# A change to a kernel

A Trainium2 kernel in Tile. Each change is traced through the code before it is run; then its result is given, and at the end why.

## The inputs

From the reference program:

~~~python
D_MODEL = 1024
BATCH = 1
SEQ = 128
DEPTH = 2
DEC_BATCH = 1
DEC_SEQ = 1024
PAST_LEN = 128
GRID_W = 64
EPS = 1e-6
ROPE_BASE = 10000.0
BLOCK = 128
NEG_INF = -1e30
D_RNN = 1024
RNN_BLOCKS = 8
RNN_BW = D_RNN // RNN_BLOCKS
CONV_W = 4
CONV_LEFT = (CONV_W - 1) // 2
LRU_C = 8.0
MLA_HEADS = 8
MLA_NOPE = 64
MLA_ROPE = 32
MLA_V = 64
Q_LORA = 384
KV_LORA = 256
MLA_WIDTH = MLA_HEADS * MLA_V
SWA_HEADS = 8
SWA_KV_HEADS = 2
SWA_GROUPS = SWA_HEADS // SWA_KV_HEADS
SWA_HD = 64
WINDOW = 128
SWA_WIDTH = SWA_HEADS * SWA_HD
N_BRANCH = 3
D_IN = (2 * D_RNN + Q_LORA + KV_LORA + MLA_ROPE + MLA_WIDTH
        + SWA_HEADS * SWA_HD + 2 * SWA_KV_HEADS * SWA_HD + SWA_WIDTH + N_BRANCH * D_MODEL)
kernel_name = "hybrid_flow_backbone_step"
~~~

The reference program's inputs, by name, type and shape:

~~~text
x_prompt: float32 [1, 128, 1024]
x_sample: float32 [1, 1024, 1024]
cache_mla_ckv: float32 [1, 2, 128, 256]
cache_mla_krope: float32 [1, 2, 128, 32]
cache_swa_k: float32 [1, 2, 128, 2, 64]
cache_swa_v: float32 [1, 2, 128, 2, 64]
state_rglru: float32 [1, 2, 2, 1024]
c: float32 [1, 1024]
c_ctx: float32 [1024]
w_mod: float32 [2, 1024, 3072]
b_mod: float32 [2, 3072]
g_norm: float32 [2, 1024]
w_in: float32 [2, 1024, 7584]
conv_w: float32 [2, 4, 1024]
conv_b: float32 [2, 1024]
lru_wa: float32 [2, 2, 8, 128, 128]
lru_ba: float32 [2, 2, 1024]
lru_wi: float32 [2, 2, 8, 128, 128]
lru_bi: float32 [2, 2, 1024]
lru_lam: float32 [2, 2, 1024]
mla_q_norm: float32 [2, 384]
mla_w_uq: float32 [2, 384, 768]
mla_kv_norm: float32 [2, 256]
mla_w_ukv: float32 [2, 256, 1024]
swa_sink: float32 [2, 8]
w_br_rnn: float32 [2, 1024, 1024]
w_br_mla: float32 [2, 512, 1024]
w_br_swa: float32 [2, 512, 1024]
w_out: float32 [2, 1024, 1024]
final_norm: float32 [1024]
~~~

## The kernel

This version passes the check below. Parts that the changes do not touch are left out, as marked.

~~~python
from contextlib import ExitStack
import numpy as np
import concourse.bass as bass
import concourse.tile as tile
from concourse import mybir
from concourse.masks import make_identity
F32 = mybir.dt.float32
F32R = mybir.dt.float32r
ACT = mybir.ActivationFunctionType
ALU = mybir.AluOpType
AX = mybir.AxisListType
PSUM = bass.MemoryType.PSUM
DRAM = bass.MemoryType.DRAM
P = 128
D = 1024
KT = 8
T = 1152
NL = 1024
NT = 9
CH = 384
NCH = 3
# ... lines 22 to 27 left out
R_QN, R_KN, R_SINK, R_N = 0, 384, 640, 648
# ... lines 29 to 35 left out
def _backbone(ctx, tc, nc, a, depth):
    def pool(name, bufs=1, side="left", space=None, stack=ctx):
        kw = {} if space is None else {"space": space}
        if space is None:
            kw["side"] = side
        return stack.enter_context(tc.tile_pool(name=name, bufs=bufs, reuse_waits="tile", **kw))
# ... lines 42 to 44 left out
    psd = pool("psd", bufs=2, space=PSUM)
    def f(x):
        return x.bitcast(F32)
    def split(hi, lo, src, hi_eng="act", lo_eng="dve"):
        if hi_eng == "act":
            nc.scalar.copy(out=hi, in_=src)
        elif hi_eng == "dve":
            nc.vector.tensor_copy(out=hi, in_=src)
        else:
            nc.gpsimd.tensor_copy(out=hi, in_=src)
        eng = nc.vector if lo_eng == "dve" else nc.gpsimd
        eng.tensor_tensor(out=lo, in0=src, in1=f(hi), op=ALU.subtract)
    def wload(src, nk, n, nm, lo_eng="pool", fp=None):
        raw = wp.tile([P, 8, P], F32, tag="wr", name=f"wr_{nm}")
        wq, t = (wp, "w") if fp is None else (fp, "f")
        hi = wq.tile([P, 8, P], F32R, tag=t + "h", name=f"wh_{nm}")
        lo = wq.tile([P, 8, P], F32R, tag=t + "l", name=f"wl_{nm}")
        def view(t):
            return t.rearrange("p k n -> p (k n)")[:, 0:nk * n].rearrange("p (k n) -> p k n", k=nk)
        raw, hi, lo = view(raw), view(hi), view(lo)
        nc.sync.dma_start(out=raw, in_=src)
        split(hi, lo, raw, "act", lo_eng)
        return hi, lo
# ... lines 68 to 74 left out
    ident = base.tile([P, P], F32, name="ident")
    make_identity(nc, ident)
    ident_r = base.tile([P, P], F32R, name="ident_r")
# ... lines 78 to 90 left out
    mask = base.tile([P, 2, P], F32R, name="mask")
# ... lines 92 to 103 left out
    def prepare(l, fp=None):
        sv = base.tile([P, V_N], F32, tag="sv", name=f"sv{l}", bufs=2)
# ... lines 106 to 111 left out
        def unit(c, q):
            def setup():
                st["w"] = wload(a["w_mod"][l, c, q], 2, 512, f"wm{l}_{c}_{q}", "dve" if fp is None and q % 2 else "pool", fp)
                return st["w"]
            def piece(w):
                wh, wl = w
                if q == 0:
                    st["ps"] = psd.tile([P, 512], F32, tag="d", name=f"mod{l}_{c}")
                ps = st["ps"]
                for k in range(2):
                    kk = 2 * q + k
# ... lines 123 to 133 left out
                nc.vector.tensor_tensor(
                    out=mo[:, :, 0:2], in0=mo[:, :, 0:2],
                    in1=sv[:, V_BMOD + 4 * c:V_BMOD + 4 * c + 4].unsqueeze(2).to_broadcast([P, 4, 2]), op=ALU.add)
                nc.vector.tensor_tensor(out=mod[:, 4 * c:4 * c + 4], in0=mo[:, :, 0:2], in1=mo[:, :, 2:4], op=ALU.add)
                if c == 3:
                    nc.vector.scalar_tensor_tensor(
                        out=ga, in0=mod[:, 8:16, :], scalar=1.0,
                        in1=sv[:, V_G:V_G + 8].unsqueeze(2).to_broadcast([P, 8, 2]), op0=ALU.add, op1=ALU.mult)
            return setup, [piece]
        def decay():
            lam = sv[:, V_LAM:V_LAM + 16]
            na = base.tile([P, 16], F32, tag="sp", name=f"na{l}", bufs=6)
            nc.vector.scalar_tensor_tensor(out=na, in0=lam, scalar=-1.0, in1=lam, op0=ALU.mult, op1=ALU.min)
            ex = base.tile([P, 16], F32, tag="sp", name=f"ex{l}", bufs=6)
            nc.gpsimd.tensor_tensor(out=ex, in0=e_t, in1=na, op=ALU.pow)
            den = base.tile([P, 16], F32, tag="sp", name=f"den{l}", bufs=6)
            nc.vector.tensor_scalar(out=den, in0=ex, scalar1=2.0, scalar2=None, op0=ALU.add)
            nc.vector.reciprocal(out=den, in_=den)
            s = base.tile([P, 16], F32, tag="sp", name=f"s{l}", bufs=6)
            nc.vector.tensor_tensor(out=s, in0=ex, in1=den, op=ALU.mult)
            s2 = base.tile([P, 16], F32, tag="sp", name=f"s2{l}", bufs=6)
            nc.vector.tensor_tensor(out=s2, in0=s, in1=s, op=ALU.mult)
            acc = base.tile([P, 16], F32, tag="sp", name=f"acc{l}", bufs=6)
            nc.vector.memset(acc, 1.0 / 17.0)
            for n in (15, 13, 11, 9, 7, 5, 3, 1):
                nc.vector.tensor_tensor(out=acc, in0=acc, in1=s2, op=ALU.mult)
                nc.vector.tensor_scalar(out=acc, in0=acc, scalar1=1.0 / n, scalar2=None, op0=ALU.add)
            nc.vector.tensor_tensor(out=acc, in0=acc, in1=s, op=ALU.mult)
            ng = base.tile([P, 16], F32, tag="sp", name=f"ng{l}", bufs=6)
            nc.vector.tensor_scalar(out=ng, in0=lam, scalar1=-4.0, scalar2=0.0, op0=ALU.mult, op1=ALU.max)
# ... lines 164 to 169 stand in the diff
        return ((0, NL - 2 * CH, 0), (NL - 2 * CH, CH, 1))
    def rstd_of(sp, pp, ptag, xt, nm):
        acc = sp.tile([P, CH], F32, tag="ssa", name=f"ssa{nm}")
        for k in range(KT):
            if k == 0:
                nc.scalar.activation(out=acc, in_=xt[:, 0], func=ACT.Square)
                continue
            sq = sp.tile([P, CH], F32, tag="sq", name=f"sq{nm}_{k}", bufs=2)
            nc.scalar.activation(out=sq, in_=xt[:, k], func=ACT.Square)
            nc.vector.tensor_tensor(out=acc, in0=acc, in1=sq, op=ALU.add)
        ps = pp.tile([P, 512], F32, tag=ptag, name=f"ss{nm}")
        r3 = sp.tile([P, 3], F32, tag="r3", name=f"r3{nm}", bufs=2)
        for i in range(3):
            nc.tensor.matmul(ps[:, i:i + 1], acc[:, i * P:(i + 1) * P], ones[:, 0:1], start=True, stop=True)
        nc.vector.tensor_scalar(out=r3, in0=ps[:, 0:3], scalar1=1.0 / D, scalar2=EPS, op0=ALU.mult, op1=ALU.add)
        nc.gpsimd.tensor_tensor(out=r3, in0=r3, in1=mhalf.to_broadcast([P, 3]), op=ALU.pow)
        dg = sp.tile([P, 3, P], F32, tag="dg", name=f"dg{nm}")
        for i in range(3):
            nc.vector.tensor_scalar(out=dg[:, i], in0=ident, scalar1=r3[:, i:i + 1], scalar2=None, op0=ALU.mult)
        ps = pp.tile([P, 512], F32, tag=ptag, name=f"rb{nm}")
        for i in range(3):
            nc.tensor.matmul(ps[:, i * P:(i + 1) * P], ones, dg[:, i], start=True, stop=True)
        rs = sp.tile([P, CH], F32, tag="rs", name=f"rs{nm}")
        nc.scalar.copy(out=rs, in_=ps[:, 0:CH])
        return rs
    def make_h(sp, pp, ptag, hp, xt, c, L, nm):
        rs = rstd_of(sp, pp, ptag, xt, nm)
        hh = hp.tile([P, KT, CH], F32R, tag=f"h{c}", name=f"hh{nm}")
        hl = hp.tile([P, KT, CH], F32R, tag=f"l{c}", name=f"hl{nm}")
        for k in range(KT):
            ht = sp.tile([P, CH], F32, tag="ht", name=f"ht{nm}_{k}", bufs=2)
            nc.vector.tensor_tensor(out=ht, in0=xt[:, k], in1=rs, op=ALU.mult)
# ... lines 202 to 207 left out
    for setup, pieces in mod_units:
# ... lines 209 to 213 left out
    with tc.tile_pool(name="init", bufs=2, reuse_waits="tile") as sp:
# ... lines 215 to 218 left out
    for l in range(depth):
        sv = L["sv"]
# ... lines 221 to 223 left out
        gs_d = dr.tile([P, 4, T], F32, name=f"gs{l}")
        sg_d = [dr.tile([P, T], F32, name=f"sg{l}_{m}") for m in range(24)]
        u_d = [dr.tile([P, T], F32, name=f"u{l}_{m}") for m in range(8)]
# ... lines 227 to 229 left out
        qs_d = dr.tile([NT, P, 512], F32, name=f"qs{l}")
        kv_d = dr.tile([NT, P, 256], F32, name=f"kv{l}")
        ym_d = [dr.tile([P, T], F32, name=f"ym{l}_{m}") for m in range(4)]
        ys_d = dr.tile([P, 4, T], F32, name=f"ys{l}")
# ... lines 234 to 238 left out
        def in_unit(tag, m, evac, fp=None):
            def setup():
                return wload(a["w_fm"][l, m], KT, P, f"in{l}_{m}", fp=fp)
            def piece(c, w):
                wh, wl = w
                ps = psr.tile([P, 512], F32, tag=tag, name=f"in{l}_{m}_{c}")
                mm3(ps[:, 0:CH], [((wh[:, k], wl[:, k]), hchunk(k, c)) for k in range(KT)])
                evac(c, ps[:, 0:CH])
            return setup, [lambda w, c=c: piece(c, w) for c in range(NCH)]
        with ExitStack() as rst:
# ... lines 249 to 340 left out
                def setup():
                    wh = tp.tile([P, KT, 384], F32R, tag="twh", name=f"twh{l}_{gi}")
                    wl = tp.tile([P, KT, 384], F32R, tag="twl", name=f"twl{l}_{gi}")
                    for q in range(4):
                        raw = wp.tile([P, 8, P], F32, tag="wr", name=f"twr{l}_{gi}_{q}")
                        raw = raw.rearrange("p a b -> p (a b)")[:, 0:2 * n].rearrange("p (k n) -> p k n", k=2)
                        nc.sync.dma_start(out=raw, in_=a["w_tm"][l, :, 2 * q:2 * q + 2, off:off + n])
                        split(wh[:, 2 * q:2 * q + 2, 0:n], wl[:, 2 * q:2 * q + 2, 0:n], raw, "act", "pool")
                    return wh, wl
                def piece(t, w):
                    wh, wl = w
                    ps = psr.tile([P, 512], F32, tag="b", name=f"tm{l}_{gi}_{t}")
                    mm3(ps[:, 0:n], [(htok(k, t), (wh[:, k, 0:n], wl[:, k, 0:n])) for k in range(KT)])
                    evac(t, ps[:, 0:n])
                return setup, [lambda w, t=t: piece(t, w) for t in range(NT)]
            def rms_row(ps, n, off, out, nm):
                ss = ep.tile([P, 1], F32, tag="ss", name=f"ss{nm}")
# ... lines 358 to 375 left out
            def rope_rows(ps, nb, t, ct, st, out, nm):
                b3 = ps.rearrange("p (b e) -> p b e", e=64)
                o3 = out.rearrange("p (b e) -> p b e", e=64)
                tmp = ep.tile([P, 256], F32, tag="rt", name=f"rt{nm}")
# ... lines 380 to 398 left out
            def ev_kv(t, ps):
                o = ep.tile([P, 384], F32, tag="eo", name=f"okv{l}_{t}")
                if t < 8:
                    rope_rows(ps[:, 0:128], 2, t, 0, 1, o[:, 0:128], f"k{l}_{t}")
                    nc.scalar.copy(out=o[:, 128:256], in_=ps[:, 128:256])
                else:
                    nc.scalar.copy(out=o[:, 0:256], in_=ps)
                    nc.sync.dma_start(out=a["o_k"][l], in_=o[:, 0:128])
                    nc.sync.dma_start(out=a["o_v"][l], in_=o[:, 128:256])
                nc.sync.dma_start(out=kv_d[t], in_=o[:, 0:256])
            def ev_silu(dst):
                def go(c, ps):
# ... lines 411 to 413 left out
                    nc.sync.dma_start(out=dst[:, c * CH:(c + 1) * CH], in_=o)
                return go
            def ev_sig(dst):
                def go(c, ps):
                    o = ep.tile([P, 384], F32, tag="eo", name="osg")
                    nc.scalar.activation(out=o, in_=ps, func=ACT.Sigmoid)
                    nc.sync.dma_start(out=dst[:, c * CH:(c + 1) * CH], in_=o)
                return go
            tms = (ev_cq, ev_ck, ev_qs(0), ev_qs(1), ev_kv)
            Ln, mod_units, decay = prepare(l + 1, fp) if l + 1 < depth else (None, [], None)
            if decay:
                decay()
            fill = []
            for i in range(5):
                fill.append(tm_unit(i, tms[i]))
                if i < 4:
                    fill.append(in_unit("b", 16 + i, ev_silu(gm_d[i]), fp))
                    fill.append(in_unit("b", 20 + i, ev_silu(gs_d[:, i]), fp))
# ... lines 432 to 447 stand in the diff
                for ft in range(8):
                    for i in range(18):
                        next(R)
                        for _ in range(RF[i]):
                            next(F, None)
                for _ in F:
                    pass
# ... lines 455 to 479 stand in the diff
            yp = pool(f"yrp{l}", stack=mst)
            sp = pool(f"yrs{l}", bufs=3, stack=mst)
            ps6 = pool(f"ps6{l}", bufs=4, space=PSUM, stack=mst)
            ys = []
            for k in range(8):
                raw = sp.tile([P, T], F32, tag="yraw", name=f"yraw{l}_{k}", bufs=2)
                nc.sync.dma_start(out=raw, in_=yr_d[k])
                yh = yp.tile([P, T], F32R, tag=f"yh{k}", name=f"yh{l}_{k}")
# ... lines 488 to 494 stand in the diff
            nc.sync.dma_start(out=krt, in_=a["rope_k"])
            cqh = mp.tile([P, 3, T], F32R, name=f"cqh{l}")
            cql = mp.tile([P, 3, T], F32R, name=f"cql{l}")
            ckh = mp.tile([P, 2, 1280], F32R, name=f"ckh{l}")
            ckl = mp.tile([P, 2, 1280], F32R, name=f"ckl{l}")
            def tr_group(n, dst_h, dst_l, srcs, nm):
                ps = psd.tile([P, 512], F32, tag="d", name=f"tr{nm}")
                for i, s in enumerate(srcs):
                    nc.tensor.transpose(ps[:, i * P:(i + 1) * P], s, ident)
                w = len(srcs) * P
                nc.scalar.copy(out=dst_h, in_=ps[:, 0:w])
                nc.vector.tensor_tensor(out=dst_l, in0=ps[:, 0:w], in1=f(dst_h), op=ALU.subtract)
            for g0 in range(0, NT, 3):
                raws = []
                for t in range(g0, g0 + 3):
                    r = mprep.tile([P, 384], F32, tag="rcq", name=f"rcq{l}_{t}", bufs=3)
                    nc.sync.dma_start(out=r, in_=cq_d[t])
                    raws.append(r)
# ... lines 513 to 515 left out
            for g0 in range(0, 10, 2):
                raws = []
                for t in range(g0, g0 + 2):
                    r = mprep.tile([P, 384], F32, tag="rcq", name=f"rck{l}_{t}", bufs=3)
                    src = ck_d[t] if t < 8 else (a["c_ckv"][l] if t == 8 else ck_d[8])
                    nc.sync.dma_start(out=r[:, 0:256], in_=src)
                    raws.append(r)
# ... lines 523 to 538 left out
            KK = []
            for d in range(3):
                KK.append((mp.tile([P, 1280], F32R, name=f"kh{l}_{d}"), mp.tile([P, 1280], F32R, name=f"kl{l}_{d}")))
            for g0 in range(0, 10, 2):
# ... lines 543 to 545 left out
                cs = slice(g0 * P, (g0 + 2) * P)
                for d in range(3):
                    rs = slice(64, 128) if d == 0 else slice(0, 64)
# ... lines 549 to 563 left out
            def gen_k(p):
                wh, wl = wload(a["w_uk"][l, p], 2, P, f"uk{l}_{p}")
                def piece(c0, c1):
                    ps = psd.tile([P, 512], F32, tag="d", name=f"k{l}_{p}_{c0}")
                    n = c1 - c0
                    mm3(ps[:, 0:n], [((wh[:, k], wl[:, k]), (ckh[:, k, c0:c1], ckl[:, k, c0:c1])) for k in range(2)])
                    for d in range(2):
                        rs = slice(64 * d, 64 * d + 64)
                        kh, kl = kk_of(2 * p + d)
                        nc.scalar.copy(out=kh[rs, c0:c1], in_=ps[rs, 0:n])
                        nc.vector.tensor_tensor(out=kl[rs, c0:c1], in0=ps[rs, 0:n], in1=f(kh[rs, c0:c1]), op=ALU.subtract)
# ... lines 575 to 580 left out
                def piece(c):
                    cs = slice(c * CH, (c + 1) * CH)
                    ps = psd.tile([P, 512], F32, tag="d", name=f"q{l}_{h}_{c}")
                    mm3(ps[:, 0:CH], [((wh[:, k], wl[:, k]), (cqh[:, k, cs], cql[:, k, cs])) for k in range(3)])
                    qf = mq.tile([P, CH], F32, tag="qf", name=f"qf{l}_{h}_{c}")
                    nc.vector.tensor_tensor(out=qf, in0=ps[:, 0:CH], in1=tab[:, h % 2, cs], op=ALU.mult)
                    split(qh[:, cs], ql[:, cs], qf, "act", "pool")
# ... lines 588 to 591 left out
                def piece(t):
                    ps = psd.tile([P, 512], F32, tag="d", name=f"v{l}_{g}_{t}")
                    cs = slice(t * P, (t + 1) * P)
                    mm3(ps[:, 0:256], [((ckh[:, k, cs], ckl[:, k, cs]), (wh[:, k], wl[:, k])) for k in range(2)])
                    v = mq.tile([P, 4, P], F32R, tag="v", name=f"v{l}_{g}_{t}", bufs=11)
                    p4 = ps[:, 0:256].rearrange("p (h e) -> p h e", e=64)
                    for d in range(2):
                        ho = 64 * d
                        nc.scalar.copy(out=v[:, d::2, ho:ho + 64], in_=p4[:, d::2, :])
                    for d in range(2):
                        ho, lo = 64 * d, 64 * (1 - d)
                        nc.vector.tensor_tensor(out=v[:, d::2, lo:lo + 64], in0=p4[:, d::2, :],
                                                in1=f(v[:, d::2, ho:ho + 64]), op=ALU.subtract)
                    st["V", g][t] = v
# ... lines 606 to 611 left out
                    pts.append(mq.tile([P, P], F32, tag="pc", name=f"pc{l}_{h}"))
# ... lines 613 to 617 left out
                mxs = [mq.tile([P, 8], F32, tag="mx", name=f"mx{l}_{h}_{pr}_{i}", bufs=6) for i in range(3)]
# ... lines 619 to 658 left out
            def attend_pieces(u):
                h, pr = u
                V = st["V", h // 4]
                pts = st.pop(("p", u))
                n = 384 if pr == 3 else 256
                nm = f"{l}_{h}_{pr}"
                cs = slice(pr * 256, pr * 256 + n)
                d = h % 2
                rs, ro = slice(64 * d, 64 * d + 64), slice(64 - 64 * d, 128 - 64 * d)
                parts = {}
                def tr(j):
                    ps = psd.tile([P, 512], F32, tag="d", name=f"pt{nm}_{j}")
                    w = 0
                    for k in (2 * j, 2 * j + 1):
                        for q in range(2):
                            if k < 9:
                                nc.tensor.transpose(ps[:, w:w + P], pts[q][:, k * P:(k + 1) * P], ident)
                                w += P
                    if j == 4 and pr == 3:
                        nc.tensor.transpose(ps[:, w:w + P], pts[2], ident)
                        w += P
                    ph = mq.tile([P, 512], F32R, tag="ph", name=f"ph{nm}_{j}", bufs=4)
                    pl = mq.tile([P, 512], F32R, tag="pl", name=f"pl{nm}_{j}", bufs=4)
                    nc.scalar.copy(out=ph[:, 0:w], in_=ps[:, 0:w])
                    nc.vector.tensor_tensor(out=pl[:, 0:w], in0=ps[:, 0:w], in1=f(ph[:, 0:w]), op=ALU.subtract)
                    parts[j] = (ph, pl)
                def pv(j):
                    if j == 0:
                        parts["O"] = pso.tile([P, 512], F32, tag="o", name=f"o{nm}")
                    O = parts["O"]
# ... lines 689 to 698 left out
                    tmp = mq.tile([P, CH], F32, tag="ot", name=f"ot{nm}", bufs=1)
                    gt = mq.tile([P, CH], F32, tag="gt", name=f"gt{nm}")
                    nc.sync.dma_start(out=gt[rs, 0:n], in_=gm_d[h // 2][rs, cs])
                    nc.scalar.copy(out=tmp[rs, 0:n], in_=O[ro, 0:n])
                    yt = mq.tile([P, CH], F32, tag="y", name=f"y{nm}", bufs=1)
                    nc.vector.tensor_tensor(out=yt[rs, 0:n], in0=O[rs, 0:n], in1=tmp[rs, 0:n], op=ALU.add)
                    nc.gpsimd.tensor_tensor(out=yt[rs, 0:n], in0=yt[rs, 0:n], in1=gt[rs, 0:n], op=ALU.mult)
                    nc.sync.dma_start(out=ym_d[h // 2][rs, cs], in_=yt[rs, 0:n])
                return [lambda j=j: tr(j) for j in range(5)], [lambda j=j: pv(j) for j in range(5)]
            units = [(h, pr) for h in range(8) for pr in range(4)]
            with tc.manual_schedule(engines={mybir.EngineType.PE}):
                for pc in gen_k(0) + gen_q(0) + gen_v(0):
                    pc()
                for pc in soft_pieces(units[0])[0]:
                    pc()
                extra, tail = [], []
                for i, u in enumerate(units):
                    h, pr = u
                    S, C = soft_pieces(units[i + 1]) if i + 1 < len(units) else ([], [])
                    if pr == 0 and h < 7:
                        q = gen_q(h + 1)
                        k = gen_k((h + 1) // 2) if h % 2 else []
                        extra = [[q[j]] + k[j:j + 1] for j in range(3)]
                    E = extra.pop(0) if extra else []
                    E = C + E
                    W = gen_v(1) if u == (3, 3) else []
                    Tp, Vp = attend_pieces(u)
                    order = (S[0:2] + tail[0:1] + S[2:3] + tail[1:2] + Tp[0:1] + S[3:4] + Tp[1:2] + S[4:5] + Vp[0:1] + W[0:2] +
                             Tp[2:3] + S[5:6] + Vp[1:2] + W[2:4] + Tp[3:4] + E[0:1] + Vp[2:3] + W[4:6] + E[1:2] + Tp[4:5] + E[2:])
                    tail = Vp[3:]
                    if W or i + 1 == len(units):
                        order += tail + W[6:]
                        tail = []
                    for pc in order:
# ... lines 733 to 884 stand in the diff
        UH = [hp.tile([P, KT, CH], F32R, tag=f"h{c}", name=f"uh{l}_{c}") for c in range(NCH)]
        UL = [hp.tile([P, KT, CH], F32R, tag=f"l{c}", name=f"ul{l}_{c}") for c in range(NCH)]
        ps6 = pool(f"psf{l}", bufs=6, space=PSUM, stack=fst)
        with ExitStack() as wst:
            ysp = pool(f"ysp{l}", stack=wst)
            sp = pool(f"sws{l}", bufs=3, stack=wst)
            ysw = []
            for k in range(4):
                raw = sp.tile([P, T], F32, tag="yraw", name=f"ysraw{l}_{k}", bufs=2)
                nc.sync.dma_start(out=raw, in_=ys_d[:, k, :])
                yh = ysp.tile([P, T], F32R, name=f"ysh{l}_{k}")
                yl = ysp.tile([P, T], F32R, name=f"ysl{l}_{k}")
                split(yh, yl, raw, "act", "pool")
# ... lines 898 to 904 stand in the diff
        fp = pool(f"fp{l}", stack=fst)
        H2 = [None] * NCH
        for chunks in ((0, 1), (2,)):
            xn = {c: fp.tile([P, KT, CH], F32, tag="xn", name=f"xn{l}_{c}", bufs=2) for c in chunks}
            for m in range(KT):
                wh, wl = wload(a["w_out"][l, m], KT, P, f"wo{l}_{m}_{chunks[0]}")
                for c in chunks:
                    cs = slice(c * CH, (c + 1) * CH)
                    xo = fp.tile([P, CH], F32, tag="xo", name=f"xo{l}_{m}_{c}", bufs=3)
                    nc.sync.dma_start(out=xo, in_=xsrc[:, m, cs])
                    ps = ps6.tile([P, 512], F32, tag="f", name=f"wo{l}_{m}_{c}")
                    mm3(ps[:, 0:CH], [((wh[:, k], wl[:, k]), (UH[c][:, k], UL[c][:, k])) for k in range(KT)])
                    for s0, s1, w in segs(c):
                        nc.vector.scalar_tensor_tensor(out=xn[c][:, m, s0:s1], in0=ps[:, s0:s1],
                                                       scalar=L["mod"][:, 16 + m, w:w + 1], in1=xo[:, s0:s1],
                                                       op0=ALU.mult, op1=ALU.add)
                    if not last:
                        nc.sync.dma_start(out=xdr[:, m, cs], in_=xn[c][:, m])
            for c in chunks:
                if not last:
                    H2[c] = make_h(fp, ps6, "f", hp, xn[c], c, Ln, f"h{l}_{c}")
                else:
                    rs = rstd_of(fp, ps6, "f", xn[c], f"y{c}")
                    for k in range(KT):
                        nc.vector.scalar_tensor_tensor(out=xn[c][:, k], in0=xn[c][:, k], scalar=fn[:, k:k + 1], in1=rs,
                                                       op0=ALU.mult, op1=ALU.mult)
                        nc.sync.dma_start(out=a["o_y"][:, k, c * CH:(c + 1) * CH], in_=xn[c][:, k])
# ... lines 932 to 935 left out
        L = Ln
    nc.sync.dma_start(out=a["o_rg"], in_=rg)
def _tables():
    def tables(rot):
        rows = NL // 64
# ... lines 941 to 950 left out
    cs, ss = tables(64)
# ... lines 952 to 965 left out
    mask = np.stack([lowm, upm], axis=1)
# ... lines 967 to 980 left out
        lead, kk, n = w.shape[:-2], w.shape[-2] // P, w.shape[-1] // P
# ... lines 982 to 1006 left out
    sv = np.zeros((dep, P, V_N), np.float32)
# ... lines 1008 to 1014 left out
    rows = np.concatenate([i["mla_q_norm"], i["mla_kv_norm"], i["swa_sink"]], axis=1)
# ... lines 1016 to 1046 left out
~~~

## The check

Each version is built for the chip and then run in the instruction-level simulator with its race detector on. The run must end, and the outputs must be finite and agree with the reference within bounds. A version can fail by a data race, a semaphore race, a deadlock, NaN or inf, wrong values, a read of memory that it has not written, or a refusal by the build. The simulator fills memory that was never written with NaN and refuses most reads of bytes that still belong to an earlier tile. Tile gives a tile its slot at its first write; tiles of one tag take their slots in the order in which the code first writes them, while other ready work may be reordered; a deadlock over slots is found when the kernel is built.

## Change 1, to the kernel above

~~~diff
--- before.py
+++ after.py
@@ -164,6 +164,16 @@
             nc.vector.scalar_tensor_tensor(out=s4, in0=acc, scalar=8.0, in1=ng, op0=ALU.mult, op1=ALU.add)
             nc.vector.tensor_scalar(out=m8, in0=s4, scalar1=-2.0, scalar2=None, op0=ALU.mult)
         return {"sv": sv, "mod": mod, "ga": ga, "s4": s4, "m8": m8}, [unit(c, q) for c in range(6) for q in range(4)], decay
+    def stream(units):
+        w = units[0][0]()
+        for i, (_, pieces) in enumerate(units):
+            nxt = None
+            for j, pc in enumerate(pieces):
+                if j == 0 and i + 1 < len(units):
+                    nxt = units[i + 1][0]()
+                pc(w)
+                yield
+            w = nxt
     def segs(c):
         if c < 2:
             return ((0, CH, 0),)
@@ -432,16 +442,6 @@
             for m in range(24):
                 fill.append(in_unit("b", 24 + m, ev_sig(sg_d[m]), fp))
                 fill += mod_units[m:m + 1]
-            def stream(units):
-                w = units[0][0]()
-                for i, (_, pieces) in enumerate(units):
-                    nxt = None
-                    for j, pc in enumerate(pieces):
-                        if j == 0 and i + 1 < len(units):
-                            nxt = units[i + 1][0]()
-                        pc(w)
-                        yield
-                    w = nxt
             F = stream(fill)
             R = stream([u for ft in range(8) for u in rnn_units(ft)])
             with tc.manual_schedule(engines={mybir.EngineType.PE}):
@@ -455,25 +455,38 @@
                 for _ in R:
                     pass
         hst.close()
-        def merge(pp, tag, sp, name, nk, wsrc, ys, br, first, store):
-            for m in range(8):
-                wh, wl = wload(wsrc[m], nk, P, f"{name}{l}_{m}")
-                for c in range(NCH):
+        def merge(pp, tag, sp, name, nk, wsrc, ys, br, first, whole, store):
+            def unit(m):
+                r = {}
+                def setup():
+                    return wload(wsrc[m], nk, P, f"{name}{l}_{m}")
+                def load(tag, src, c):
+                    if not whole:
+                        t = sp.tile([P, CH], F32, tag=tag, name=f"{tag}{name}{l}_{m}_{c}")
+                        nc.sync.dma_start(out=t, in_=src[:, c * CH:(c + 1) * CH])
+                        return t
+                    if c == 0:
+                        r[tag] = sp.tile([P, T], F32, tag=tag, name=f"{tag}{name}{l}_{m}", bufs=2)
+                        nc.sync.dma_start(out=r[tag], in_=src)
+                    return r[tag][:, c * CH:(c + 1) * CH]
+                def piece(c, w):
+                    wh, wl = w
                     cs = slice(c * CH, (c + 1) * CH)
-                    sg = sp.tile([P, CH], F32, tag="msg", name=f"msg{name}{l}_{m}_{c}")
-                    nc.sync.dma_start(out=sg, in_=sg_d[8 * br + m][:, cs])
-                    uo = None
-                    if not first:
-                        uo = sp.tile([P, CH], F32, tag="muo", name=f"muo{name}{l}_{m}_{c}")
-                        nc.sync.dma_start(out=uo, in_=u_d[m][:, cs])
+                    sg = load("msg", sg_d[8 * br + m], c)
+                    uo = None if first else load("muo", u_d[m], c)
                     ps = pp.tile([P, 512], F32, tag=tag, name=f"mg{name}{l}_{m}_{c}")
                     mm3(ps[:, 0:CH], [((wh[:, k], wl[:, k]), (ys[k][0][:, cs], ys[k][1][:, cs])) for k in range(nk)])
                     nc.vector.tensor_tensor(out=sg, in0=ps[:, 0:CH], in1=sg, op=ALU.mult)
                     if not first:
                         nc.gpsimd.tensor_tensor(out=sg, in0=sg, in1=uo, op=ALU.add)
-                    store(m, c, cs, sg)
-        def store_u(m, c, cs, sg):
-            nc.sync.dma_start(out=u_d[m][:, cs], in_=sg)
+                    if store is not None:
+                        store(m, c, cs, sg)
+                    elif not whole:
+                        nc.sync.dma_start(out=u_d[m][:, cs], in_=sg)
+                    elif c == NCH - 1:
+                        nc.sync.dma_start(out=u_d[m], in_=r["msg"])
+                return setup, [lambda w, c=c: piece(c, w) for c in range(NCH)]
+            return stream([unit(m) for m in range(8)])
         with ExitStack() as ast:
             mp = pool(f"mla{l}", side="right", stack=ast)
             mst = ExitStack()
@@ -488,7 +501,8 @@
                 yl = yp.tile([P, T], F32R, tag=f"yl{k}", name=f"yl{l}_{k}")
                 split(yh, yl, raw, "act", "dve")
                 ys.append((yh, yl))
-            merge(ps6, "b", sp, "rnn", 8, a["w_br_rnn"][l], ys, 0, True, store_u)
+            for _ in merge(ps6, "b", sp, "rnn", 8, a["w_br_rnn"][l], ys, 0, True, False, None):
+                pass
             pst = ExitStack()
             mprep = pool(f"mprep{l}", bufs=2, side="right", stack=pst)
             krt = mprep.tile([P, 8, 2, 32], F32, name=f"krt{l}", bufs=1)
@@ -733,152 +747,195 @@
                         pc()
         with ExitStack() as sst:
             ymp = pool(f"ymp{l}", side="right", stack=sst)
-            sp = pool(f"mgs{l}", bufs=3, side="right", stack=sst)
-            with ExitStack() as qst:
-                swp = pool(f"swa{l}", stack=qst)
-                sq = pool(f"swaq{l}", bufs=2, stack=qst)
-                psw = pool(f"psw{l}", bufs=1, space=PSUM, stack=qst)
-                QT = [swp.tile([P, T], F32R, name=f"qt{l}_{h}") for h in range(8)]
-                KH = [swp.tile([P, 1280], F32R, name=f"skh{l}_{g}") for g in range(2)]
-                KL = [swp.tile([P, 1280], F32R, name=f"skl{l}_{g}") for g in range(2)]
-                VV = swp.tile([P, 10, 2, P], F32R, name=f"sv{l}")
-                snk = swp.tile([P, 8], F32, name=f"snk{l}")
-                nc.sync.dma_start(out=snk, in_=a["rows"][l][:, R_SINK:R_SINK + 8])
-                for t in range(10):
-                    kk = sq.tile([P, 2, 2, 64], F32, tag="kk", name=f"kk{l}_{t}")
-                    vv = sq.tile([P, 2, 64], F32, tag="vv", name=f"vv{l}_{t}")
-                    if t == 8:
-                        ks, vs = a["c_k"][l], a["c_v"][l]
+            sp = pool(f"mgs{l}", bufs=2, side="right", stack=sst)
+            swp = pool(f"swa{l}", stack=sst)
+            sq = pool(f"swaq{l}", bufs=2, stack=sst)
+            psw = pool(f"psw{l}", bufs=2, space=PSUM, stack=sst)
+            KH = [swp.tile([P, 1280], F32R, name=f"skh{l}_{g}") for g in range(2)]
+            KL = [swp.tile([P, 1280], F32R, name=f"skl{l}_{g}") for g in range(2)]
+            VV = swp.tile([P, 10, 2, P], F32R, name=f"sv{l}")
+            snk = swp.tile([P, 8], F32, name=f"snk{l}")
+            qt, soft = {}, {}
+            def kv_src(t):
+                if t == 8:
+                    return a["c_k"][l], a["c_v"][l]
+                s = kv_d[min(t, 8)]
+                return s[:, 0:P], s[:, P:2 * P]
+            def q_load(t):
+                qr = sq.tile([P, 8, 2, 64], F32, tag="qr", name=f"qr{l}_{t}")
+                for i in range(2):
+                    nc.sync.dma_start(out=qr[:, :, i, :], in_=qs_d[t].rearrange("p (h e) -> p h e", e=64))
+                qt["raw", t] = qr
+            def k_load(t0):
+                kk = sq.tile([P, 2, 2, 2, 64], F32, tag="kk", name=f"kk{l}_{t0}")
+                for t in (t0, t0 + 1):
+                    for i in range(2):
+                        nc.sync.dma_start(out=kk[:, t - t0, :, i, :], in_=kv_src(t)[0].rearrange("p (g e) -> p g e", g=2))
+                qt["k", t0] = kk
+            def v_load():
+                vr = sq.tile([P, 10, P], F32, tag="vr", name=f"vr{l}", bufs=1)
+                nc.sync.dma_start(out=vr[:, 0:8], in_=kv_d[0:8].rearrange("t p e -> p t e")[:, :, P:2 * P])
+                for t in (8, 9):
+                    nc.sync.dma_start(out=vr[:, t], in_=kv_src(t)[1])
+                for g in range(2):
+                    nc.scalar.copy(out=VV[:, :, g, 64 * g:64 * g + 64], in_=vr[:, :, 64 * g:64 * g + 64])
+                for g in range(2):
+                    nc.vector.tensor_tensor(out=VV[:, :, g, 64 - 64 * g:128 - 64 * g], in0=vr[:, :, 64 * g:64 * g + 64],
+                                            in1=f(VV[:, :, g, 64 * g:64 * g + 64]), op=ALU.subtract)
+            def k_prep(t0):
+                kk = qt.pop(("k", t0))
+                ps = psd.tile([P, 512], F32, tag="d", name=f"skt{l}_{t0}")
+                for g in range(2):
+                    for i in range(2):
+                        o = (2 * g + i) * P
+                        nc.tensor.transpose(ps[:, o:o + P], kk[:, i, g].rearrange("p a e -> p (a e)"), ident)
+                cs = slice(t0 * P, (t0 + 2) * P)
+                for g in range(2):
+                    nc.scalar.copy(out=KH[g][:, cs], in_=ps[:, 256 * g:256 * g + 256])
+                for g in range(2):
+                    nc.vector.tensor_tensor(out=KL[g][0:64, cs], in0=ps[0:64, 256 * g:256 * g + 256], in1=f(KH[g][0:64, cs]),
+                                            op=ALU.subtract)
+            def q_prep(t, g):
+                qr = qt["raw", t]
+                q = sq.tile([P, 512], F32R, tag="qt", name=f"qt{l}_{t}_{g}", bufs=5)
+                ps = psd.tile([P, 512], F32, tag="d", name=f"sqt{l}_{t}_{g}")
+                for i in range(4):
+                    nc.tensor.transpose(ps[:, i * P:(i + 1) * P], qr[:, 4 * g + i].rearrange("p a e -> p (a e)"), ident)
+                nc.scalar.copy(out=q, in_=ps)
+                nc.vector.tensor_tensor(out=q[64:128], in0=ps[64:128], in1=f(q[64:128]), op=ALU.subtract)
+                qt[t, g] = q
+            def blocks_of(n):
+                return [b for b in (n - 1, n, n + 1) if 0 <= b < 8] + [8] if n < 8 else [9]
+            def s_soft(n, g):
+                blocks = blocks_of(n)
+                w = len(blocks) * P
+                mx = sq.tile([P, 4, 4], F32, tag="mx", name=f"smx{l}_{n}_{g}", bufs=4)
+                pts = []
+                soft[n, g] = pts
+                runs = []
+                for i, b in enumerate(blocks):
+                    if runs and runs[-1][1] + runs[-1][2] == b:
+                        runs[-1][2] += 1
                     else:
-                        s = kv_d[t if t < 8 else 8]
-                        ks, vs = s[:, 0:128], s[:, 128:256]
-                    nc.sync.dma_start(out=kk[:, :, 0, :], in_=ks.rearrange("p (g e) -> p g e", g=2))
-                    nc.sync.dma_start(out=vv, in_=vs.rearrange("p (g e) -> p g e", g=2))
-                    nc.gpsimd.tensor_copy(out=kk[:, :, 1, :], in_=kk[:, :, 0, :])
-                    for g in range(2):
-                        ps = psd.tile([P, 512], F32, tag="d", name=f"skt{l}_{t}_{g}")
-                        nc.tensor.transpose(ps[:, 0:P], kk[:, g].rearrange("p a e -> p (a e)"), ident)
-                        cs = slice(t * P, (t + 1) * P)
-                        nc.scalar.copy(out=KH[g][:, cs], in_=ps[:, 0:P])
-                        nc.vector.tensor_tensor(out=KL[g][0:64, cs], in0=ps[0:64, 0:P], in1=f(KH[g][0:64, cs]), op=ALU.subtract)
-                        ho, lo = 64 * g, 64 - 64 * g
-                        nc.scalar.copy(out=VV[:, t, g, ho:ho + 64], in_=vv[:, g])
-                        nc.vector.tensor_tensor(out=VV[:, t, g, lo:lo + 64], in0=vv[:, g], in1=f(VV[:, t, g, ho:ho + 64]), op=ALU.subtract)
-                for t in range(NT):
-                    qr = sq.tile([P, 8, 2, 64], F32, tag="qr", name=f"qr{l}_{t}", bufs=1)
-                    nc.sync.dma_start(out=qr[:, :, 0, :], in_=qs_d[t].rearrange("p (h e) -> p h e", e=64))
-                    nc.gpsimd.tensor_copy(out=qr[:, :, 1, :], in_=qr[:, :, 0, :])
-                    for h0 in range(0, 8, 4):
-                        ps = psd.tile([P, 512], F32, tag="d", name=f"sqt{l}_{t}_{h0}")
+                        runs.append([i, b, 1])
+                def head(j):
+                    h = 4 * g + j
+                    S = psw.tile([P, 512], F32, tag="s", name=f"ss{l}_{n}_{h}", bufs=3)
+                    q = qt[n, g][:, j * P:(j + 1) * P]
+                    for i, b, cnt in runs:
+                        o = S[:, i * P:(i + cnt) * P]
+                        ks = slice(b * P, (b + cnt) * P)
+                        msk = [(ii, blocks[ii]) for ii in range(i, i + cnt)
+                               if n < 8 and blocks[ii] < 8 and abs(blocks[ii] - n) == 1]
+                        nc.tensor.matmul(o, q, KH[g][:, ks], start=True, stop=False)
+                        nc.tensor.matmul(o, q[0:64], KL[g][0:64, ks], start=False, stop=not msk)
+                        for z, (ii, bb) in enumerate(msk):
+                            nc.tensor.matmul(S[:, ii * P:(ii + 1) * P], ident_r, mask[:, 0 if bb == n - 1 else 1, :],
+                                             start=False, stop=z == len(msk) - 1)
+                    nc.vector.tensor_reduce(out=mx[:, 0, j:j + 1], in_=S[:, 0:w], axis=AX.X, op=ALU.max)
+                    nc.vector.tensor_scalar(out=mx[:, 0, j:j + 1], in0=mx[:, 0, j:j + 1], scalar1=snk[:, h:h + 1],
+                                            scalar2=-1.0, op0=ALU.max, op1=ALU.mult)
+                    pt = sq.tile([P, 512], F32, tag="pt", name=f"spt{l}_{n}_{h}", bufs=12)
+                    nc.scalar.activation(out=pt[:, 0:w], in_=S[:, 0:w], func=ACT.Exp, bias=mx[:, 0, j:j + 1],
+                                         accum_out=mx[:, 1, j:j + 1])
+                    pts.append(pt)
+                    if j == 3:
+                        nc.vector.tensor_tensor(out=mx[:, 2], in0=snk[:, 4 * g:4 * g + 4], in1=mx[:, 0], op=ALU.add)
+                        nc.scalar.activation(out=mx[:, 2], in_=mx[:, 2], func=ACT.Exp)
+                        nc.vector.tensor_tensor(out=mx[:, 1], in0=mx[:, 1], in1=mx[:, 2], op=ALU.add)
+                        nc.vector.reciprocal(out=mx[:, 3], in_=mx[:, 1])
                         for i in range(4):
-                            nc.tensor.transpose(ps[:, i * P:(i + 1) * P], qr[:, h0 + i].rearrange("p a e -> p (a e)"), ident)
-                        cs = slice(t * P, (t + 1) * P)
-                        for i in range(4):
-                            q = QT[h0 + i]
-                            pv = ps[:, i * P:(i + 1) * P]
-                            nc.scalar.copy(out=q[:, cs], in_=pv)
-                            nc.vector.tensor_tensor(out=q[64:128, cs], in0=pv[64:128], in1=f(q[64:128, cs]), op=ALU.subtract)
-                def blocks_of(n):
-                    return [b for b in (n - 1, n, n + 1) if 0 <= b < 8] + [8] if n < 8 else [9]
-                sst2 = {}
-                def s_soft(n, g):
-                    blocks = blocks_of(n)
-                    w = len(blocks) * P
-                    mx = sq.tile([P, 4, 4], F32, tag="mx", name=f"smx{l}_{n}_{g}", bufs=4)
-                    pts = []
-                    sst2[n, g] = pts
-                    runs = []
-                    for i, b in enumerate(blocks):
-                        if runs and runs[-1][1] + runs[-1][2] == b:
-                            runs[-1][2] += 1
-                        else:
-                            runs.append([i, b, 1])
-                    def head(j):
-                        h = 4 * g + j
-                        S = psw.tile([P, 512], F32, tag="s", name=f"ss{l}_{n}_{h}", bufs=3)
-                        q = QT[h][:, n * P:(n + 1) * P]
-                        for i, b, cnt in runs:
-                            o = S[:, i * P:(i + cnt) * P]
-                            ks = slice(b * P, (b + cnt) * P)
-                            msk = [(ii, blocks[ii]) for ii in range(i, i + cnt)
-                                   if n < 8 and blocks[ii] < 8 and abs(blocks[ii] - n) == 1]
-                            nc.tensor.matmul(o, q, KH[g][:, ks], start=True, stop=False)
-                            nc.tensor.matmul(o, q[0:64], KL[g][0:64, ks], start=False, stop=not msk)
-                            for z, (ii, bb) in enumerate(msk):
-                                nc.tensor.matmul(S[:, ii * P:(ii + 1) * P], ident_r, mask[:, 0 if bb == n - 1 else 1, :],
-                                                 start=False, stop=z == len(msk) - 1)
-                        nc.vector.tensor_reduce(out=mx[:, 0, j:j + 1], in_=S[:, 0:w], axis=AX.X, op=ALU.max)
-                        nc.vector.tensor_scalar(out=mx[:, 0, j:j + 1], in0=mx[:, 0, j:j + 1], scalar1=snk[:, h:h + 1],
-                                                scalar2=-1.0, op0=ALU.max, op1=ALU.mult)
-                        pt = sq.tile([P, 512], F32, tag="pt", name=f"spt{l}_{n}_{h}", bufs=9)
-                        nc.scalar.activation(out=pt[:, 0:w], in_=S[:, 0:w], func=ACT.Exp, bias=mx[:, 0, j:j + 1],
-                                             accum_out=mx[:, 1, j:j + 1])
-                        pts.append(pt)
-                        if j == 3:
-                            nc.vector.tensor_tensor(out=mx[:, 2], in0=snk[:, 4 * g:4 * g + 4], in1=mx[:, 0], op=ALU.add)
-                            nc.scalar.activation(out=mx[:, 2], in_=mx[:, 2], func=ACT.Exp)
-                            nc.vector.tensor_tensor(out=mx[:, 1], in0=mx[:, 1], in1=mx[:, 2], op=ALU.add)
-                            nc.vector.reciprocal(out=mx[:, 3], in_=mx[:, 1])
-                            for i in range(4):
-                                nc.gpsimd.tensor_scalar(out=pts[i][:, 0:w], in0=pts[i][:, 0:w], scalar1=mx[:, 3, i:i + 1],
-                                                        scalar2=1.0, op0=ALU.mult, op1=ALU.mult)
-                    return [lambda j=j: head(j) for j in range(4)]
-                def s_attend(n, g):
-                    blocks = blocks_of(n)
-                    nb = len(blocks)
-                    pts = sst2.pop((n, g))
-                    if g == 0:
-                        gt = sq.tile([P, 4, P], F32, tag="gt", name=f"sgt{l}_{n}")
-                        nc.sync.dma_start(out=gt, in_=gs_d[:, :, n * P:(n + 1) * P])
-                        yt = sq.tile([P, 4, P], F32, tag="yt", name=f"syt{l}_{n}")
-                        sst2["y", n] = (gt, yt)
-                    gt, yt = sst2["y", n]
-                    parts = {}
-                    def tr(i):
-                        ps = psd.tile([P, 512], F32, tag="d", name=f"spt{l}_{n}_{g}_{i}")
-                        for j in range(4):
-                            nc.tensor.transpose(ps[:, j * P:(j + 1) * P], pts[j][:, i * P:(i + 1) * P], ident)
-                        ph = sq.tile([P, 512], F32R, tag="ph", name=f"sph{l}_{n}_{g}_{i}", bufs=4)
-                        pl = sq.tile([P, 512], F32R, tag="pl", name=f"spl{l}_{n}_{g}_{i}", bufs=4)
-                        split(ph, pl, ps, "act", "dve")
-                        parts[i] = (ph, pl)
-                    def pv(i):
-                        if i == 0:
-                            parts["O"] = psw.tile([P, 512], F32, tag="o", name=f"so{l}_{n}_{g}", bufs=1)
-                        O = parts["O"]
-                        ph, pl = parts[i]
-                        nc.tensor.matmul(O, VV[:, blocks[i], g], ph, start=i == 0, stop=False)
-                        nc.tensor.matmul(O, VV[:, blocks[i], g], pl, start=False, stop=i == nb - 1)
-                        if i < nb - 1:
-                            return
-                        rs, ro = slice(64 * g, 64 * g + 64), slice(64 - 64 * g, 128 - 64 * g)
-                        tmp = sq.tile([P, 512], F32, tag="ot", name=f"sot{l}_{n}_{g}", bufs=1)
-                        nc.scalar.copy(out=tmp[rs], in_=O[ro])
-                        nc.vector.tensor_tensor(out=yt[rs].rearrange("p a b -> p (a b)"), in0=O[rs], in1=tmp[rs], op=ALU.add)
-                        if g == 1:
-                            nc.gpsimd.tensor_tensor(out=yt, in0=yt, in1=gt, op=ALU.mult)
-                            nc.sync.dma_start(out=ys_d[:, :, n * P:(n + 1) * P], in_=yt)
-                    return [lambda i=i: tr(i) for i in range(nb)], [lambda i=i: pv(i) for i in range(nb)]
-                su = [(n, g) for n in range(NT) for g in range(2)]
-                with tc.manual_schedule(engines={mybir.EngineType.PE}):
-                    for pc in s_soft(*su[0]):
+                            nc.gpsimd.tensor_scalar(out=pts[i][:, 0:w], in0=pts[i][:, 0:w], scalar1=mx[:, 3, i:i + 1],
+                                                    scalar2=1.0, op0=ALU.mult, op1=ALU.mult)
+                return [lambda j=j: head(j) for j in range(4)]
+            def s_attend(n, g):
+                blocks = blocks_of(n)
+                nb = len(blocks)
+                pts = soft.pop((n, g))
+                if g == 0:
+                    gt = sq.tile([P, 4, P], F32, tag="gt", name=f"sgt{l}_{n}")
+                    nc.sync.dma_start(out=gt, in_=gs_d[:, :, n * P:(n + 1) * P])
+                    yt = sq.tile([P, 4, P], F32, tag="yt", name=f"syt{l}_{n}")
+                    soft["y", n] = (gt, yt)
+                gt, yt = soft["y", n]
+                parts = {}
+                def tr(i):
+                    ps = psd.tile([P, 512], F32, tag="d", name=f"spt{l}_{n}_{g}_{i}")
+                    for j in range(4):
+                        nc.tensor.transpose(ps[:, j * P:(j + 1) * P], pts[j][:, i * P:(i + 1) * P], ident)
+                    ph = sq.tile([P, 512], F32R, tag="ph", name=f"sph{l}_{n}_{g}_{i}", bufs=4)
+                    pl = sq.tile([P, 512], F32R, tag="pl", name=f"spl{l}_{n}_{g}_{i}", bufs=4)
+                    split(ph, pl, ps, "act", "dve")
+                    parts[i] = (ph, pl)
+                def pv(i):
+                    if i == 0:
+                        parts["O"] = psw.tile([P, 512], F32, tag="o", name=f"so{l}_{n}_{g}", bufs=1)
+                    O = parts["O"]
+                    ph, pl = parts[i]
+                    nc.tensor.matmul(O, VV[:, blocks[i], g], ph, start=i == 0, stop=False)
+                    nc.tensor.matmul(O, VV[:, blocks[i], g], pl, start=False, stop=i == nb - 1)
+                    if i < nb - 1:
+                        return
+                    rs, ro = slice(64 * g, 64 * g + 64), slice(64 - 64 * g, 128 - 64 * g)
+                    tmp = sq.tile([P, 512], F32, tag="ot", name=f"sot{l}_{n}_{g}", bufs=1)
+                    nc.scalar.copy(out=tmp[rs], in_=O[ro])
+                    nc.vector.tensor_tensor(out=yt[rs].rearrange("p a b -> p (a b)"), in0=O[rs], in1=tmp[rs], op=ALU.add)
+                    if g == 1:
+                        nc.gpsimd.tensor_tensor(out=yt, in0=yt, in1=gt, op=ALU.mult)
+                        nc.sync.dma_start(out=ys_d[:, :, n * P:(n + 1) * P], in_=yt)
+                return [lambda i=i: tr(i) for i in range(nb)], [lambda i=i: pv(i) for i in range(nb)]
+            nc.sync.dma_start(out=snk, in_=a["rows"][l][:, R_SINK:R_SINK + 8])
+            k_load(0)
+            q_load(0)
+            k_load(8)
+            q_load(1)
+            ym = []
+            for k in range(4):
+                raw = sp.tile([P, T], F32, tag="yraw", name=f"ymraw{l}_{k}", bufs=1)
+                nc.sync.dma_start(out=raw, in_=ym_d[k])
+                yh = ymp.tile([P, T], F32R, name=f"ymh{l}_{k}")
+                yl = ymp.tile([P, T], F32R, name=f"yml{l}_{k}")
+                split(yh, yl, raw, "act", "pool" if k % 2 else "dve")
+                ym.append((yh, yl))
+            M = merge(psw, "m", sp, "mla", 4, a["w_br_mla"][l], ym, 1, False, True, None)
+            def mg(n):
+                for _ in range(n):
+                    next(M, None)
+            su = [(n, g) for n in range(NT) for g in range(2)]
+            with tc.manual_schedule(engines={mybir.EngineType.PE}):
+                k_prep(0)
+                q_prep(0, 0)
+                k_prep(8)
+                k_load(2)
+                q_prep(0, 1)
+                k_load(4)
+                for pc in s_soft(0, 0):
+                    pc()
+                k_prep(2)
+                k_load(6)
+                q_prep(1, 0)
+                v_load()
+                mg(2)
+                k_prep(4)
+                k_prep(6)
+                mg(1)
+                for pc in s_soft(0, 1):
+                    pc()
+                q_prep(1, 1)
+                mg(1)
+                for i, (n, g) in enumerate(su):
+                    S = s_soft(*su[i + 2]) if i + 2 < len(su) else []
+                    Tp, Vp = s_attend(n, g)
+                    Qp = [lambda z=su[i + 4]: q_prep(*z)] if i + 4 < len(su) else []
+                    if Qp and g == 0:
+                        q_load(su[i + 4][0])
+                    m1 = [lambda: mg(1)]
+                    m2 = [lambda i=i: mg(2 if i >= 12 else 1 if i % 4 == 0 else 0)]
+                    order = (Tp[0:1] + S[0:1] + Tp[1:2] + S[1:2] + Vp[0:1] + Tp[2:3] + m1 + Vp[1:2] + S[2:3] +
+                             Tp[3:4] + Vp[2:3] + Qp + S[3:4] + m2 + Vp[3:])
+                    for pc in order:
                         pc()
-                    for i, u in enumerate(su):
-                        S = s_soft(*su[i + 1]) if i + 1 < len(su) else []
-                        Tp, Vp = s_attend(*u)
-                        order = Tp[0:2] + S[0:1] + Vp[0:1] + Tp[2:3] + S[1:2] + Vp[1:2] + Tp[3:4] + S[2:3] + Vp[2:3] + S[3:4] + Vp[3:]
-                        for pc in order:
-                            pc()
-                ym = []
-                for k in range(4):
-                    raw = sp.tile([P, T], F32, tag="yraw", name=f"ymraw{l}_{k}", bufs=1)
-                    nc.sync.dma_start(out=raw, in_=ym_d[k])
-                    yh = ymp.tile([P, T], F32R, name=f"ymh{l}_{k}")
-                    yl = ymp.tile([P, T], F32R, name=f"yml{l}_{k}")
-                    split(yh, yl, raw, "act", "pool")
-                    ym.append((yh, yl))
-                pm = pool(f"psm{l}", bufs=2, space=PSUM, stack=qst)
-                merge(pm, "m", sp, "mla", 4, a["w_br_mla"][l], ym, 1, False, store_u)
+                mg(24)
         fst = ExitStack()
         hst = ExitStack()
         hp = pool(f"hp{l + 1}", side="right", stack=hst)
@@ -898,7 +955,8 @@
                 ysw.append((yh, yl))
             def keep_u(m, c, cs, sg):
                 split(UH[c][:, m], UL[c][:, m], sg, "act", "dve")
-            merge(ps6, "f", sp, "swa", 4, a["w_br_swa"][l], ysw, 2, False, keep_u)
+            for _ in merge(ps6, "f", sp, "swa", 4, a["w_br_swa"][l], ysw, 2, False, True, keep_u):
+                pass
         last = l + 1 == depth
         if not last:
             xdr = dr.tile([P, KT, T], F32, name=f"x{l + 1}")
~~~

### Trace

1. Hunks in order.
 a. `stream` moves from inside the `rst` block to `_backbone` scope, body unchanged.
 b. `merge` becomes a generator of `unit(m)` with prefetch. A `whole` flag loads `[P, T]` tiles for tags `msg` and `muo`, `bufs=2`.
 c. The rnn call uses `whole=False, store=None`.
 d. The SWA section: `QT` goes and `qt` tiles come (5 slots). `kk` covers two blocks, `vr` (1 slot) replaces `vv`, `qr` has 2 slots and `pt` 12. PSUM tag `m` joins `psw`. The MLA merge `M` is interleaved, and softmax runs two units ahead.
 e. The swa merge uses `whole=True` with `keep_u`.

2. Hunk a. Does `stream` need anything from its old scope? It uses only `units`. It is defined before the layer loop, so both `F`, `R` and `merge` find it. It is lazy: `units[0][0]()` runs at the first `next`. With 8 units, the setup of m+1 is called at j=0 of m, before `pc(w)`. At m=7 `nxt` stays None and is never used.

3. Weight slots. At piece 0 of m, `wload` for m+1 takes `wr`, `wh`, `wl`. So, for the prefetch, the tags need two slots each, since unit m is still to be read. The `wp` line is left out. The printed MLA code puts `gen_k(0) + gen_q(0) + gen_v(0)` in one list, and `gen_k` calls `wload` on building the list, before any piece runs; what the other two do at that point is left out. `gen_k((h + 1) // 2)` is likewise built while earlier weights are still in use. The setup of m+2 comes after all pieces of m are emitted, so the slot of m is released by earlier PE work. Nothing printed makes this a cycle.

4. Names in `merge`. `load(tag, src, c)` shadows `tag`, but `piece` uses the outer `tag` in `pp.tile(..., tag=tag)`: "b", "m" or "f". `r` is made per `unit(m)`, so m+1 cannot overwrite m's tile. `sp` is the parameter. `l` is read while that same layer runs, since every generator is drained in its layer.

5. Whole tiles, unit m=0. At c=0 `r["msg"]` takes a slot and loads all of `sg_d[8]`, then `muo` loads `u_d[0]`. c=1 and c=2 return slices 384:768 and 768:1152, bytes which that DMA wrote. DVE multiplies in place, with one PSUM and one SBUF input. Pool adds two SBUF operands, so no PSUM reaches Pool. At c=2 `nc.sync.dma_start(out=u_d[m], in_=r["msg"])` stores all three slices.
 Can the store of `u_d[m]` overtake its own load? The add reads `uo`, and the store reads the add's result, so data order closes it. Unit 2 waits for unit 0's store, which depends only on earlier PE work. At m=7 the same holds.

6. rnn call: `first` true, so `uo` is None. `elif not whole` stores each chunk into `u_d[m][:, cs]`, as `store_u` did. In the swa call `store` is `keep_u`, and `UH`, `UL` get each c, m once.

7. PSUM banks: `psd` 2, `psw` s 3 + o 1 + m 2 (pool default 2). The sum is 8, and the Trainium skill's PSUM page gives 8 banks per partition. The old code had 2 + 4 + 2 as well. `ast`'s pools are closed before `sst` opens.

8. SBUF in the SWA phase, per partition. Removed: `QT` 8·4608 = 36,864. Added: `qt` 10,240; `qr` 4,096; `kk` 2,048; `vr` 5,120 less `vv` 1,024; `pt` 3·2,048 = 6,144; `msg` and `muo` 18,432 against 9,216. Added net: 10,240+4,096+2,048+4,096+6,144+9,216 = 35,840. The phase shrinks by 1,024 bytes.
 The final merge grows by 9,216. It holds UH/UL 73,728 + ysp 36,864 + sws 27,648 = 138,240, against about 169,760 in the SWA phase above the same base and `wp`. It fits.

9. K path. `k_load(0)` writes `kk[:, 0..1, :, 0..1, :]`, all 512 elements, by four DMAs. `k_load(8)` uses `kv_src(8)` = cache and `kv_src(9)` = `kv_d[8]`, as the old t=8 and t=9 did. `kk[:, i, g]` is `[P,2,64]`, flattened to 128 columns. The transpose lands at (2g+i)·128, so g's two blocks are columns 256g to 256g+255, which matches `cs`.
 Slots (2): loads 0, 8; prep 0, prep 8; load 2 reuses 0's, load 4 reuses 8's; prep 2; load 6 reuses 2's; preps 4 and 6. Each reuse follows its reader in code. No cycle.

10. Are K columns there before use? `s_soft(0, 0)` has blocks [0, 1, 8], after `k_prep(0)` and `k_prep(8)`. `s_soft(0, 1)` and all loop units follow preps 2, 4 and 6. Unit (8, g) uses block 9, from `k_prep(8)`. Columns 0 to 1279 are all written.

11. V path. `vr[:, 0:8]` comes from `kv_d` rows t, p, e permuted to p, t, e, columns 128:256; t=8 and 9 come separately. `VV[:, :, g, 64g:64g+64]` takes hi and the other half takes lo, as before. Start partitions are all 0, so the vector page's quadrant warning is not met. `v_load()` precedes every `pv`.

12. Q path. `q_prep(t, g)` transposes four heads 4g..4g+3, copies 512 columns, then rows 64:128 become ps minus hi. Inputs are one PSUM and one SBUF, both at partition 64. `head(j)` takes columns j·128, matching h = 4g+j.
 Trips: before the loop (0,0), (0,1), (1,0), (1,1) are prepared. i=0 prepares su[4]=(2,0) after `q_load(2)`, and S uses su[2]. i=12 has g=0 and loads t=8; i=13 prepares su[17]=(8,1). At i, live tiles are units i+2 to i+4, three of five slots. For `qr`, load 2 at i=0 needs raw 0, whose last reader `q_prep(0, 1)` is earlier; load 3 at i=2 needs raw 1, read by `q_prep(1, 1)` earlier.

13. `pt` with 12 slots. PE is in manual order, so a slot waiting on later PE work could deadlock. At i=0, units 0 and 1 hold 8 and S for unit 2 takes 4. At i=1, `S[0]` needs unit 0's first tile; all `Tp` of unit 0 ran at i=0. At i=8 units 8, 9, 10 hold 12, and unit 7 has finished. At i=16 and 17 S is empty. Exactly enough, with no reader later in PE order. `mx` (4 slots) covers three units.

14. Order in a trip. nb=4: Tp0, Tp1, Vp0, Tp2, Vp1, Tp3, Vp2, Vp3; each `pv(i)` follows `tr(i)`, and at most three of the four `ph`/`pl` slots are live. nb=3 ends at Vp2, nb=1 at Vp0. `o` has one slot: the next unit's Vp0 waits on ACT and DVE evacuation only.
 In tag `s`, evacuation needs DVE max and ACT exp, whose `pt` slot was shown free. Tag `m` waits on DVE, which needs the `msg` load. None waits on a later PE instruction.

15. Does M finish, and with its inputs? The `ym` tiles are split before M's first `next`. Four pieces run before the loop, others by `m1` and `m2`, and `mg(24)` drains the rest; extra `next(M, None)` calls are harmless. All eight `u_d` are stored before the swa merge reads them. `n` and `g` are loop variables of `_backbone`, but the printed closures here take theirs as parameters or from loops of their own.

16. Weighing. No race, missing write or illegal operand was found; Tile orders the shared PSUM banks and DRAM tiles. The riskiest new access is the `pt` slot reuse two units ahead under a fixed PE order, closed by `bufs=12` and by all `Tp` of unit i preceding trip i+1. The remaining uncertainty is the left-out `wp` depth. The forecast is that the version passes.

Verdict before the run: it passes the check (chance of passing: 90 in 100).

### Result

The version passed the check.

## Why change 1 passed

A near version read memory that it had not written, or went out of bounds:

~~~text
RuntimeError: Attempt to read data for sbuf tensor skh0_0_13382 (id: 1509) accessed memory that's potentially conflicting with
  - tab0_8966 (line 575, 
~~~

From that version to this one:

~~~diff
--- before.py
+++ after.py
@@ -751,5 +751,5 @@
             swp = pool(f"swa{l}", stack=sst)
             sq = pool(f"swaq{l}", bufs=2, stack=sst)
-            psw = pool(f"psw{l}", bufs=1, space=PSUM, stack=sst)
+            psw = pool(f"psw{l}", bufs=2, space=PSUM, stack=sst)
             KH = [swp.tile([P, 1280], F32R, name=f"skh{l}_{g}") for g in range(2)]
             KL = [swp.tile([P, 1280], F32R, name=f"skl{l}_{g}") for g in range(2)]
@@ -888,5 +888,5 @@
             k_load(0)
             q_load(0)
-            k_load(2)
+            k_load(8)
             q_load(1)
             ym = []
@@ -906,17 +906,17 @@
                 k_prep(0)
                 q_prep(0, 0)
-                k_prep(2)
+                k_prep(8)
+                k_load(2)
+                q_prep(0, 1)
                 k_load(4)
-                q_prep(0, 1)
-                k_load(6)
                 for pc in s_soft(0, 0):
                     pc()
+                k_prep(2)
+                k_load(6)
+                q_prep(1, 0)
+                v_load()
+                mg(2)
                 k_prep(4)
-                k_load(8)
-                q_prep(1, 0)
-                mg(2)
                 k_prep(6)
-                v_load()
-                k_prep(8)
                 mg(1)
                 for pc in s_soft(0, 1):
~~~

The place where the near version broke is the cache block of K. `blocks_of(0)` gives [0, 1, 8], so the first softmax unit reads `KH[0]` and `KL[0]` at columns 1024 to 1151 through `KH[g][:, ks]` and `KL[g][0:64, ks]`. Only `k_prep(8)` writes those columns. This version keeps the read right by calling `k_load(8)` second and `k_prep(8)` ahead of `for pc in s_soft(0, 0)`.

The near version called `k_prep(0)` and `k_prep(2)`, blocks 0 to 3, before that softmax, and `k_prep(8)` after it. Its message says a read of `skh0_0_13382` met bytes that may still belong to `tab0_8966`, an older tile. The message names the tensor only, but block 8 is the one block of `KH[0]` that `s_soft(0, 0)` reads and that no earlier prep had written. The deciding rule, from the check's text, is that the simulator refuses most reads of bytes that still belong to an earlier tile.

The other reads hold too. All five preps, 0, 8, 2, 4 and 6, come before `s_soft(0, 1)`, so `KH[1]` and block 9, which `k_prep(8)` writes, are also written in time. The 12 `pt` slots cover three units of four heads, and `psd`, `s`, `o` and `m` take 2 + 3 + 1 + 2 = 8 PSUM banks.

On a chip. No chip run of this version is shown, and a pass in the simulator leaves that open.

The trace in hindsight. The forecast was right. Step 10 decided it: it lists blocks [0, 1, 8] and the two preps ahead of `s_soft(0, 0)`, the very order the near version lacked, though step 16 ranked `pt` reuse as riskier.

Step 15 is false in "`mg(24)` drains the rest". Four pieces run before the loop; trips 0 to 11 add 15, trip 12 adds 3, and trip 13 finishes all 24, so nothing is left. Step 14's "at most three" slots is a loose bound: the order reaches two.

Step 8's sums recount to 35,840 added and 169,760 held. Step 3 is false in asking two slots of `wr`: `raw` is read only in `split`, not by the matmuls of unit m, so only the hi and lo tags need two for the prefetch. Step 3 rested on the left-out `wp` line; the pass settles that depth as enough in the simulator.

To carry over. When operand preparation is interleaved with its consumers, list for the first consumer every block index it reads, out-of-sequence ones such as the cache block included, and find the call that writes each before it.
